# A change to a kernel

A Trainium2 kernel in raw Bass. Each change is traced through the code before it is run; then its result is given, and at the end why.

## The inputs

From the reference program:

~~~python
D_MODEL = 2048
BATCH = 1
SEQ = 256
DEPTH = 1
CHUNK = 64
Q_BLOCK = 128
MIX_WIDTH = D_MODEL
EPS = 1e-6
MLA_HEADS = 8
MLA_Q_LORA = 512
MLA_KV_LORA = 256
MLA_NOPE = 128
MLA_ROPE = 64
MLA_V = 128
ROPE_BASE = 10000.0
SB_HEADS = 8
SB_DIM = 64
FOX_HEADS = 8
FOX_DIM = 64
IN_SIZES = (MLA_Q_LORA, MLA_KV_LORA, MLA_ROPE, 3 * SB_HEADS * SB_DIM, 3 * FOX_HEADS * FOX_DIM, FOX_HEADS)
IN_WIDTH = MLA_Q_LORA + MLA_KV_LORA + MLA_ROPE + 3 * SB_HEADS * SB_DIM + 3 * FOX_HEADS * FOX_DIM + FOX_HEADS
OUT_SIZES = (MLA_HEADS * MLA_V, SB_HEADS * SB_DIM, FOX_HEADS * FOX_DIM)
D_FF = 4 * D_MODEL
kernel_name = 'hybrid_mla_stickbreak_fox_block'
_drawn_inputs = setup_inputs
def setup_inputs(seed: int = 0) -> dict:
    key = jax.random.key(seed)
    ks = jax.random.split(key, 20)
    n = jax.random.normal
    f32 = jnp.float32
    L, D = DEPTH, D_MODEL
    return {
        'x': n(ks[0], (BATCH, SEQ, D), f32),
        'c': n(ks[1], (BATCH, D), f32),
        'w_ada': n(ks[2], (L, D, 6 * D), f32) * (0.5 * D ** -0.5),
        'b_ada': n(ks[3], (L, 6 * D), f32) * 0.01,
        'norm_mix': 1.0 + 0.02 * n(ks[4], (L, D), f32),
        'w_in': n(ks[5], (L, D, IN_WIDTH), f32) * D ** -0.5,
        'q_norm': 1.0 + 0.02 * n(ks[6], (L, MLA_Q_LORA), f32),
        'w_uq': n(ks[7], (L, MLA_Q_LORA, MLA_HEADS * (MLA_NOPE + MLA_ROPE)), f32) * MLA_Q_LORA ** -0.5,
        'kv_norm': 1.0 + 0.02 * n(ks[8], (L, MLA_KV_LORA), f32),
        'w_ukv': n(ks[9], (L, MLA_KV_LORA, MLA_HEADS * (MLA_NOPE + MLA_V)), f32) * MLA_KV_LORA ** -0.5,
        'b_forget': 0.1 * n(ks[10], (L, FOX_HEADS), f32),
        'out_norm': 1.0 + 0.02 * n(ks[11], (L, MIX_WIDTH), f32),
        'w_out': n(ks[12], (L, MIX_WIDTH, D), f32) * MIX_WIDTH ** -0.5,
        'norm_ffn': 1.0 + 0.02 * n(ks[13], (L, D), f32),
        'w_ff1': n(ks[14], (L, D, D_FF), f32) * D ** -0.5,
        'w_ff2': n(ks[15], (L, D_FF, D), f32) * D_FF ** -0.5,
        'final_norm': 1.0 + 0.02 * n(ks[16], (D,), f32),
    }
def setup_inputs(seed=0):
    import zlib
    import numpy as np
    out = dict(_drawn_inputs(seed))
    spreads = {}
    factors = {'b_ada': 2.997,
     'norm_mix': 8.0,
     'q_norm': 8.0,
     'kv_norm': 8.0,
     'b_forget': 8.0,
     'out_norm': 21.845,
     'norm_ffn': 16.76,
     'final_norm': 24.563}
    for name, (base, spread) in spreads.items():
        noise = np.random.default_rng([zlib.crc32(name.encode()), seed]).standard_normal(out[name].shape)
        drawn = base * np.exp(spread * noise) if base else spread * noise
        out[name] = __import__('jax').numpy.asarray(drawn.astype(out[name].dtype))
    for name, factor in factors.items():
        out[name] = (out[name] * factor).astype(out[name].dtype)
    return out
~~~

## The kernel

This version passes the check below. Parts that the changes do not touch are left out, as marked.

~~~python
from contextlib import ExitStack
import numpy as np
import concourse.bass as bass
from concourse import mybir
P = 128
D, S, FF = 2048, 256, 8192
EPS = 1e-6
KT = D // P
H, QL, KVL, NOPE, ROPE, VD = 8, 512, 256, 128, 64, 128
DH = 64
CHUNK, ROPE_BASE = 64, 10000.0
MASKED = -1e30
BW = 512
UK = 2
UC = UK * BW
RING = 4
LOADS = 7
LAG = RING
U_IN = 8 * (KT // UK)
U_UQ, U_UKV = 3 * (QL // P // UK), 4 * (KVL // P // UK)
U_LAT = U_UQ + U_UKV
LAT_ENDS = [1, 3, 5, 6, 7, 8, 9]
U_OUT = (D // BW) * (KT // UK)
HALF = FF // 2 // P
U_FF1 = (FF // 2 // BW) * (KT // UK)
U_FF2 = (D // BW) * (HALF // UK)
B_LAT = U_IN
B_OUT = B_LAT + U_LAT
B_FF = B_OUT + U_OUT
UNITS = B_FF + 2 * (U_FF1 + U_FF2)
ADA = 4
SH_A, SC_A, G_A, SH_M, SC_M, G_M = range(6)
PARTS = (1, 1, 2, 2, 2)
PART_AT = (0, 1, 2, 4, 6, 8)
BLOCKS = 8
V_BLOCKS = (4, 7)
A_GA, A_SHM, A_SCM, A_GM, A_END = 32, 64, 96, 128, 160
WHOLE = 4
A_EARLY = 18
A_X, A_OUT = A_GA + A_EARLY, A_GA + A_EARLY + 48
def ada_of(a):
    if a < A_GA:
        return (SC_A, SH_A)[a % 2], a // 2, None
    if a < A_GM:
        m, half = (a - A_GA, 0) if a < A_X else (a - A_X, 1) if a < A_OUT else (a - A_OUT + A_EARLY, 0)
        return (G_A, SH_M, SC_M)[m // KT], m % KT, half
    pair, side, half = a // 4, a % 2, a % 4 // 2
    return G_M, pair % 8 * 2 + side, half
def ada_part(a):
    return a - A_GA if a < A_X else a - A_X if a < A_OUT else a - A_OUT + A_EARLY
def ada_slot(a):
    return a % WHOLE if a < A_GA else (a - A_GA) % ADA
def ada_round(a):
    return a // WHOLE + 1 if a < A_GA else (a - A_GA) // ADA + 1
def ada_before(a):
    return a - WHOLE if a < A_GA else A_GA - WHOLE + (a - A_GA) // 2 if a < A_GA + ADA else a - ADA
ADA_STOPS = ((4, 4, 5, 6, 7, 8, 8, 9, 10), (10, 11, 12, 12, 13, 14, 15, 16, 16),
             (16, 17, 18, 20, 21, 22, 24, 24, 24), (24, 25, 26, 28, 29, 30, 32, 32, 32),
             (32, 35, 38, 41, 43, 44, 46, 48, 50))
def ada_ahead(u):
    if u < 6:
        return 3 + u
    return min(8 + (8 * (u - 6) + 12) // 13, 16 + max(0, u - 18) // 2) if u < 51 else 32 + 3 * (u - 51) // 2
USE_XS = 0
USE_IN = 1
USE_LST = 37
USE_OUT = 42
USE_FFN = 46
USE_FF1A, USE_FF2A, USE_FF1B, USE_FF2B, USE_END = 47, 55, 59, 67, 71
READY_XS, READY_ROT, READY_FFN, READY_END = 1, 2, 3, 4
R_MIX, R_CQ, R_CKV, R_O, R_FFN = 0, 8, 10, 11, 19
C_C, C_B, C_MIX, C_FFN, C_OUT, C_FIN, C_QN, C_KVN, C_BF, C_ONE, C_ID = np.cumsum(
    [0, D // P, 6 * KT, KT, KT, KT, KT, QL // P, KVL // P, 1, P]).tolist()
C_END = C_ID + P
K_ROT, K_COS, K_SIN, K_TRI, K_NEG, K_SEL, K_BF = np.cumsum([0, P, S, S, P, P, H]).tolist()
K_END = K_BF + 4 * P // 2
F32, F32R, BF16 = mybir.dt.float32, mybir.dt.float32r, mybir.dt.bfloat16
ALU, ACT, AX = mybir.AluOpType, mybir.ActivationFunctionType, mybir.AxisListType
SOFT, HEADS = 2 * H, 3 * H
AT_SB, AT_FX, AT_ML = 0, H, 2 * H
LAT_OF = ((0, 1), (2, 3), (4, 5), (6,), (7,), (8,), (9,))
TURN_LAG, WEIGH_LAG = 2, 3
STEPS = H + SOFT + WEIGH_LAG
OUT_BLOCK = (0, 0, 1, 1, 0, 0, 1, 1, 0, 0, 0, 0, 1, 1, 1, 1) + 8 * (2,) + 8 * (3,)
OUT_K = (0, 1, 0, 1, 2, 3, 2, 3, 4, 5, 6, 7, 4, 5, 6, 7) + 2 * tuple(range(8))
OUT_ENDS = (12, 16, 24, 32)
def ada_at(t):
    if t < H:
        return range(A_X + 7 * t // 2, A_X + 7 * (t + 1) // 2)
    at = lambda i: A_X + 28 + 20 * min(15, i) // 15
    return range(at(t - H), at(t - H + 1))
def ada_out(j):
    at = lambda i: A_OUT + (A_GM - A_OUT) * min(25, max(0, i - 4)) // 25
    return range(at(j), at(j + 1))
T_CQ, T_CKV, T_KR, T_F = 0, 4, 6, 7
def hybrid_block(nc, xt_in, cols_in, consts_in, w_whole, w_ada, weights, out):
    ctx = ExitStack()
    with ctx:
        def sb(name, shape, dt=F32, at=ctx):
            return at.enter_context(nc.sbuf_tensor(name, shape, dt))
        def sem(name):
            return ctx.enter_context(nc.semaphore(name))
# ... lines 103 to 125 left out
            q_nope = sb("q_nope", [P, H, S], F32, r)
            k_nope = sb("k_nope", [P, H, S], F32, r)
            q_rope = sb("q_rope", [P, H // 2, S], F32, r)
            foxA = sb("foxA", [P, S], F32, r)
            foxG = sb("foxG", [P, S], F32, r)
            foxB = sb("foxB", [P, 2, S], F32, r)
# ... lines 132 to 134 left out
            pT = sb("pT", [P, 8, S], F32, r)
            with ExitStack() as v:
                qk = sb("qk", [P, 16, S], F32, v)
# ... lines 138 to 143 left out
            o_tok = sb("o_tok", [P, 2, D], F32, r)
# ... lines 145 to 164 left out
        def scratch(t):
            return t[:, :, :].rearrange("p a b -> p (a b)")
        probs = [scratch(tmp)[:, i * 384:i * 384 + 384] for i in range(2)]
        ps = [ctx.enter_context(nc.psum_tensor(f"ps{i}", [P, 4, 512], F32)) for i in range(2)]
# ... lines 169 to 173 left out
        hi_done = sem("hi_done")
        lo_pool, lo_vec = sem("lo_pool"), sem("lo_vec")
# ... lines 176 to 190 left out
        mean_done, root_done, rstd_ready = sem("mean_done"), sem("root_done"), sem("rstd_ready")
        t_ready = sem("t_ready")
        op_hi, op_lo = sem("op_hi"), sem("op_lo")
        relu_done, relu2, squared = sem("relu_done"), sem("relu2"), sem("squared")
        act_hi, act_lo = sem("act_hi"), sem("act_lo")
        part_done = sem("part_done")
        rope_term, rope_done = sem("rope_term"), sem("rope_done")
        forget_step = sem("forget_step")
        neg_f_ready = sem("neg_f_ready")
        fox_filled = sem("fox_filled")
        fox_b_ready = sem("fox_b_ready")
        q_scaled = sem("q_scaled")
        kr_term, kr_turned, rope_turned, latent_read = sem("kr_term"), sem("kr_turned"), sem("rope_turned"), sem("latent_read")
        newton, first_newton = sem("newton"), sem("first_newton")
        warm_ready = sem("warm_ready")
        ln_step = sem("ln_step")
        scores_done = sem("scores_done")
        abs_done, exp_done, ln_done = sem("abs_done"), sem("exp_done"), sem("ln_done")
        softplus_done, sums_done, stick_ready = sem("softplus_done"), sem("sums_done"), sem("stick_ready")
        max_done = sem("max_done")
        probs_ready, probs_turned, probs_copied = sem("probs_ready"), sem("probs_turned"), sem("probs_copied")
        out_ready, out_read = sem("out_ready"), sem("out_read")
        out_squared, out_summed = sem("out_squared"), sem("out_summed")
        head_step, head_ln, head_scaled = sem("head_step"), sem("head_ln"), sem("head_scaled")
        normed, normed_mla, out_turned = sem("normed"), sem("normed_mla"), sem("out_turned")
        c_back = sem("c_back")
        result_ready = sem("result_ready")
        block = ctx.enter_context(nc.Block())
        def split(use):
            if USE_OUT <= use < USE_FFN:
                return (ps[1][:, 2:4, :], ps[0][:, 2:4, :])[(use - USE_OUT) % 2]
            if use < USE_OUT:
                return ps[0][:, 2 * (use % 2):2 * (use % 2) + 2, :]
            return ps[use % 2][:, 0:2, :]
        def quarters(banks):
            return banks.rearrange("p b (h t) -> p (b h) t", h=2)
        def set_of(use):
            return quarters(split(use))
        latents = ps[0][:, 0:2, :]
        def in_use(p, b):
            return USE_IN + 8 * p + b + (1 if USE_IN + 8 * p + b >= USE_LST else 0)
        def lo_ready(u):
            return (lo_pool, u + 1) if u < B_FF else (lo_vec, u - B_FF + 1)
        crep_all = ps[1][:, :, :].rearrange("p b n -> p (b n)")
        crep_ps = [crep_all[:, h * D // 2:(h + 1) * D // 2] for h in range(2)]
        def part_dest(b):
            if b in V_BLOCKS:
                return v_sb[:, :, :] if b == V_BLOCKS[0] else v_fx[:, :, :]
            if b < 2:
                return pT[:, 4 * b:4 * b + 4, :]
            at = 4 * (b - 2) - (4 if b > V_BLOCKS[0] else 0)
            return qk[:, at:at + 4, :]
        def part_psum(b, use):
            return split(use) if b in V_BLOCKS else set_of(use)
        def ada_in_part(p, b):
            return range(ADA_STOPS[p][b], ADA_STOPS[p][b + 1])
        def ada_room(a):
            slot = ada_slot(a)
            if a >= A_GA:
                return ada[:, slot, :]
            return (ada if slot < 2 else ada_more)[:, slot % 2 * 2:slot % 2 * 2 + 2, :].rearrange("p s n -> p (s n)")
        def ada_landed(a):
            return (whole_full if a < A_GA else ada_full)[ada_slot(a)]
        def scaled(n):
            return n - 16 if n >= R_FFN else n - 8
        def z_bank(i):
            return (ps[0][:, 2, :], ps[0][:, 3, :], ps[1][:, 0, :])[i % 3]
        def score_bank(j):
            return (ps[0][:, 2, :], ps[0][:, 3, :], ps[0][:, 0, :])[j % 3]
        def out_group(j):
            return j // 4 if j < H else 2 + (j - H) // 2
        def group_bank(g):
            return ps[1][:, g % 2, :]
        def soft_place(j):
            return AT_FX + j
        def late_bank(pair):
            return ps[0][:, 1, :] if pair < 4 else ps[0][:, pair % 2, :]
        @block.sync
        def _(sp):
            def load_unit(u):
                slot = u % LOADS
                if u >= LOADS:
                    sp.wait_ge(*lo_ready(u - LOADS))
                sp.dma_start(raw[:, slot, :, :].rearrange("p k n -> p (k n)"),
                             weights[u, :, :]).then_inc(raw_full[slot], 16)
            def load_ada(a):
                if a >= WHOLE:
                    sp.wait_ge(ada_done, ada_before(a) + 1)
                sp.dma_start(ada_room(a), w_whole[a, :, :] if a < A_GA else w_ada[a - A_GA, :, :])\
                    .then_inc(ada_landed(a), 16)
            sp.dma_start(cols[:, :], cols_in).then_inc(ld_cols, 16)
            load_ada(0)
            for b in range(4):
                sp.dma_start(xT[:, 4 * b:4 * b + 4, :].rearrange("p k t -> p (k t)"),
                             xt_in[:, 4 * b * S:(4 * b + 4) * S]).then_inc(ld_x[b], 16)
            ahead = 1
            for u in range(U_IN + LOADS + 1):
                if u == 48:
                    sp.dma_start(consts[:, 0:K_END], consts_in).then_inc(ld_const, 16)
                while ahead < min(ada_ahead(u), A_X + ADA - 1):
                    load_ada(ahead)
                    ahead += 1
                load_unit(u)
            u = U_IN + LOADS + 1
            for t in range(STEPS):
                while ahead < ada_at(t).stop + ADA:
                    load_ada(ahead)
                    ahead += 1
                for _ in LAT_OF[t] if t < len(LAT_OF) else ():
                    load_unit(u)
                    u += 1
            load_unit(u)
            u += 1
            for j in range(U_OUT):
                load_unit(u)
                u += 1
                while ahead < ada_out(j).stop + ADA:
                    load_ada(ahead)
                    ahead += 1
            for j in range(UNITS - u):
                load_unit(u + j)
                if j % 2 == 1 and A_GM + j // 2 + ADA < A_END:
                    load_ada(A_GM + j // 2 + ADA)
            for j in range(4):
                sp.wait_ge(result_ready, 4 * j + 4)
                src = (tmp, tmp2, sq, ssq)[j]
                sp.dma_start(out[:, 4 * j * S:(4 * j + 4) * S], scratch(src)).then_inc(ld_out, 16)
            sp.wait_ge(ld_out, 64)
        @block.scalar
        def _(sc):
            def hi(u):
                sc.wait_ge(raw_full[u % LOADS], 16 * (u // LOADS + 1))
                if u >= RING:
                    sc.wait_ge(unit_used, u - RING + 1)
                sc.activation(w_hi[:, u % RING, :, :], raw[:, u % LOADS, :, :], ACT.Copy).then_inc(hi_done, 1)
            def square(blocks, it, blk, added):
                sc.wait_ge(x_new, 4 * blocks + 8 * it)
                if added:
                    sc.wait_ge(ssq_done, added)
                sc.activation(sq[:, :, :], xT[:, blk:blk + 4, :], ACT.Square).then_inc(sq_done, 1)
            def square_tiles(blocks, added):
                sc.wait_ge(ssq_done, added)
                for n in range(4):
                    sc.wait_ge(x_new, 4 * blocks - 3 + n)
                    sc.activation(sq[:, n, :], xT[:, KT - 4 + n, :], ACT.Square).then_inc(sq_done, 1)
            def rough(n, halves=1):
                sc.wait_ge(mean_done, n)
                sc.activation(y0[:, 0:halves, :], rstd[:, 0:halves, :], ACT.Ln).then_inc(ln_step, 1)
                sc.wait_ge(ln_step, n)
                sc.activation(y0[:, 0:halves, :], y0[:, 0:halves, :], ACT.Exp, scale=-0.5).then_inc(root_done, 1)
            def mix_operand(j):
                sc.wait_ge(gain_ready, j + 1)
                sc.wait_ge(*((xn_first, j + 1) if j < 2 else (xn_rest, j // 2)))
                if j >= 2:
                    sc.wait_ge(op_lo, j - 1)
                else:
                    sc.wait_ge(psum_ready, READY_XS)
# ... lines 348 to 353 left out
                sc.activation(hT[:, 2 * j:2 * j + 2, 0, :], tmp[:, 2 * (j % 2):2 * (j % 2) + 2, :],
                              ACT.Copy).then_inc(op_hi, 1)
            def operand_hi(n, dst, bias):
                sc.wait_ge(t_ready, scaled(n) + 1)
                t = tmp[:, 2 * (n % 2):2 * (n % 2) + 2, :]
                if bias is None:
                    sc.activation(dst[:, :, 0, :], t, ACT.Copy).then_inc(op_hi, 1)
                else:
                    sc.activation(dst[:, 0, 0, :], t[:, 0, :], ACT.Identity, bias=bias[:, 0:1])
                    sc.activation(dst[:, 1, 0, :], t[:, 1, :], ACT.Identity, bias=bias[:, 1:2]).then_inc(op_hi, 1)
# ... lines 364 to 375 left out
            for p, n in enumerate(PARTS):
                for b in range(BLOCKS):
# ... lines 378 to 380 left out
                    if p == 0:
                        sc.wait_ge(unit_used, b + 1)
                        sc.activation(part_dest(b), part_psum(b, in_use(0, b)), ACT.Copy).then_inc(part_done, 1)
                        sc.wait_ge(part_done, b + 1)
                        sc.sem_inc(psum_free, 1)
                    if p == 0 and b == 5:
# ... lines 387 to 393 left out
                    elif b == 2:
                        sc.wait_ge(part_done, 8 * p + 2)
                        sc.activation(sq[:, :, :], pT[:, T_CQ:T_CQ + 4, :], ACT.Square).then_inc(sq_done, 1)
                        sc.activation(tmp2[:, 0:2, :], pT[:, T_CKV:T_CKV + 2, :], ACT.Square).then_inc(sq_done, 1)
                    elif b == 4:
                        sc.wait_ge(forget_step, 1)
                        sc.activation(fl, fx, ACT.Abs).then_inc(forget_step, 1)
                        sc.wait_ge(forget_step, 2)
                        sc.activation(fl, fl, ACT.Exp, scale=-1.0).then_inc(forget_step, 1)
                        sc.wait_ge(forget_step, 3)
                        sc.activation(fl, fl, ACT.Ln, bias=cols[0:H, C_ONE:C_ONE + 1]).then_inc(forget_step, 1)
                        sc.wait_ge(part_done, 8 * p + 3)
                        sc.activation(qk[:, 0:4, :], qk[:, 0:4, :], ACT.Copy, scale=DH ** -0.5).then_inc(q_scaled, 1)
                        rough(2, halves=2)
                    elif b == 5:
                        operand_hi(R_CQ, lat[:, 0:2, :, :], None)
                        operand_hi(R_CQ + 1, lat[:, 2:4, :, :], None)
                    elif b == 6:
                        operand_hi(R_CQ + 2, lat[:, 4:6, :, :], None)
                    elif b == 7:
                        sc.wait_ge(part_done, 8 * p + 6)
                        sc.activation(qk[:, 8:12, :], qk[:, 8:12, :], ACT.Copy, scale=DH ** -0.5).then_inc(q_scaled, 1)
            dests = [q_nope[:, 0:4, :], q_nope[:, 4:8, :], rope_raw[:, :, :], k_nope[:, 0:4, :],
                     k_nope[:, 4:8, :], v_mla[:, :, 0:BW], v_mla[:, :, BW:2 * BW]]
            def read_latent(n):
                sc.wait_ge(unit_used, B_LAT + LAT_OF[n][-1] + 1)
                src = latents if n >= 5 else quarters(latents)
                sc.activation(dests[n], src, ACT.Copy, scale=(NOPE + ROPE) ** -0.5 if n < 3 else 1.0)\
                    .then_inc(latent_read, 1)
            def soft_parts(i):
                e = el[:, i % 2, :]
                sc.wait_ge(scores_done, i + 1)
                if i >= 2:
                    sc.wait_ge(softplus_done, i - 1)
                sc.activation(e, z_bank(i)[:, 0:3 * P], ACT.Abs).then_inc(abs_done, 1)
                sc.wait_ge(abs_done, i + 1)
                sc.activation(e, e, ACT.Exp, scale=-1.0).then_inc(exp_done, 1)
                sc.wait_ge(exp_done, i + 1)
                sc.activation(e, e, ACT.Ln, bias=cols[:, C_ONE:C_ONE + 1]).then_inc(ln_done, 1)
            def stick_probs(i):
                sc.wait_ge(sums_done, i + 1)
                if i >= 2:
                    sc.wait_ge(out_ready, i - 1)
                sc.activation(pt[:, i % 2, :], z_bank(i)[:, 0:3 * P], ACT.Exp).then_inc(stick_ready, 1)
            def soft_probs(j):
                p, at, s = probs[j % 2], soft_place(j), score_bank(j)
                sc.wait_ge(max_done, 2 * j + 2)
                if j >= 2:
                    sc.wait_ge(probs_turned, j - 1)
                if j == 0:
                    sc.wait_ge(psum_ready, READY_ROT)
                    sc.wait_ge(rope_term, 1)
                sc.activation(p[:, 0:P], s[:, 0:P], ACT.Exp, bias=mx[:, j, 0:1], accum_out=row[:, 0, at:at + 1])
                sc.activation(p[:, P:3 * P], s[:, P:3 * P], ACT.Exp, bias=mx[:, j, 1:2],
                              accum_out=row[:, 1, at:at + 1]).then_inc(probs_ready, 1)
            def copy_pt(j):
                sc.wait_ge(probs_turned, j + 1)
                sc.wait_ge(out_ready, H - 1 + j)
                sc.activation(pt[:, j % 2, :], score_bank(j)[:, 0:3 * P], ACT.Copy).then_inc(probs_copied, 1)
            def square_outputs(n):
                sc.wait_ge(out_read, (2, 4, 6, 8)[n])
                if n:
                    sc.wait_ge(out_summed, n)
                else:
                    sc.wait_ge(rope_done, 2)
                c = (H * VD, H * VD + H * DH, 0, H * VD // 2)[n]
                sc.activation(scratch(tmp2).rearrange("p (q c) -> p q c", q=2), o_tok[:, :, c:c + BW],
                              ACT.Square).then_inc(out_squared, 1)
            def head_rough(n, at, count):
                sc.wait_ge(head_step, (1, 5, 9)[n])
                sc.activation(hy[:, :, at:at + count], hss[:, :, at:at + count], ACT.Ln).then_inc(head_ln, 1)
                sc.wait_ge(head_ln, 2 * n + 1)
                sc.activation(hy[:, :, at:at + count], hy[:, :, at:at + count], ACT.Exp, scale=-0.5).then_inc(head_ln, 1)
            def out_hi(pair):
                sc.wait_ge(out_turned, pair + 1)
                for k in range(2):
                    kt = (2 * pair + k + 8) % KT
                    dst = oT[:, kt - 8, 0, :] if pair < 4 else hT[:, kt, 0, :]
                    ins = sc.activation(dst, late_bank(pair)[:, k * S:(k + 1) * S], ACT.Copy,
                                        scale=cols[:, C_OUT + kt:C_OUT + kt + 1])
                ins.then_inc(op_hi, 1)
            for t in range(STEPS):
# ... lines 476 to 484 left out
                if t == 3:
                    sc.wait_ge(forget_step, 6)
                    sc.activation(foxG[32:32 + H, :], foxA[0:H, :], ACT.Copy, scale=-1.0).then_inc(neg_f_ready, 1)
                if 0 <= t - H - 1 < SOFT:
                    soft_probs(t - H - 1)
# ... lines 490 to 512 left out
            sc.wait_ge(c_kept, 1)
            sc.activation(crep_ps[0], c_rep[:, 0:D // 2], ACT.Copy).then_inc(c_back, 1)
            for j in range(4, 7):
                hi(B_OUT + LAG + j)
# ... lines 517 to 531 left out
            for half in range(2):
                base = B_FF + half * (U_FF1 + U_FF2)
                use1 = (USE_FF1A, USE_FF1B)[half]
                for it in range(4):
                    for b in range(2):
# ... lines 537 to 542 left out
                        sc.activation(act[:, 4 * b + 8 * it:4 * b + 8 * it + 4, 0, :], tmp2[:, :, :],
                                      ACT.Copy).then_inc(act_hi, 1)
                def down(it, last=False):
                    for b in range(2):
                        for j in range(16):
                            if not (last and b == 1 and j >= 16 - LAG):
                                hi(base + U_FF1 + LAG + 32 * it + 16 * b + j)
                        if last and b == 1:
                            square_tiles(12, 6)
                        elif half == 1:
                            square(8 + b + 1, it, 4 * b + 8 * it, 3 + b + 2 * it)
# ... lines 554 to 561 left out
        def _(gp):
            def add_squares(n):
                gp.wait_ge(sq_done, n)
                gp.tensor_tensor(ssq[:, :, :], ssq[:, :, :], sq[:, :, :], ALU.add).then_inc(ssq_done, 1)
            def lo(u):
                slot = u % RING
                gp.wait_ge(hi_done, u + 1)
                gp.tensor_tensor(w_lo[:, slot, :, :], raw[:, u % LOADS, :, :], w_hi[:, slot, :, :].bitcast(F32),
                                 ALU.subtract).then_inc(lo_pool, 1)
            gp.memset(pT[:, 0, :], 1.0).then_inc(warm_ready, 1)
            y, t, r = y0[:, 0, :], tmp2[:, 0, :], rstd[:, 0, :]
            gp.wait_ge(root_done, 1)
            gp.tensor_tensor(t, y, y, ALU.mult).then_inc(first_newton, 1)
            gp.wait_ge(first_newton, 1)
            gp.tensor_tensor(t, t, r, ALU.mult).then_inc(first_newton, 1)
            gp.wait_ge(first_newton, 2)
            gp.tensor_scalar(t, t, -0.5, 1.5, ALU.mult, ALU.add).then_inc(first_newton, 1)
            gp.wait_ge(first_newton, 3)
            gp.tensor_tensor(r, t, y, ALU.mult).then_inc(rstd_ready, 1)
            gp.wait_ge(rstd_ready, 1)
            for k in range(2):
                gp.tensor_tensor(xn[:, 2 * k:2 * k + 2, :], xT[:, 2 * k:2 * k + 2, :],
                                 rstd[:, 0, :].unsqueeze(1).to_broadcast([P, 2, S]), ALU.mult).then_inc(xn_first, 1)
            for u in range(U_IN + 4):
                lo(u)
            gp.wait_ge(unit_used, U_IN)
            gp.memset(foxA[:, :], 0.0).then_inc(fox_filled, 1)
            gp.memset(foxG[:, :], 0.0).then_inc(fox_filled, 1)
            gp.wait_ge(fox_filled, 2)
            gp.memset(foxA[32:32 + H, :], 1.0).then_inc(fox_filled, 1)
            gp.wait_ge(fox_filled, 3)
            gp.memset(foxG[0:H, :], 1.0).then_inc(fox_filled, 1)
            gp.wait_ge(fox_filled, 4)
            def fox_operand(n):
                if n >= 2:
                    gp.wait_ge(scores_done, H + n - 1)
                gp.tensor_scalar(foxB[:, n % 2, :], foxG[:, :], consts[:, K_SEL + n:K_SEL + n + 1], None,
                                 ALU.mult).then_inc(fox_b_ready, 1)
            cos4 = consts[:, K_COS:K_COS + S].unsqueeze(1).to_broadcast([P, 4, S])
            for v in range(4, 10):
                lo(B_LAT + v)
            gp.wait_ge(neg_f_ready, 1)
            fox_operand(0)
            fox_operand(1)
            gp.wait_ge(latent_read, 3)
            gp.tensor_tensor(q_rope[:, :, :], rope_raw[:, :, :], cos4, ALU.mult).then_inc(rope_term, 1)
            for v in range(10, 10 + LAG):
                lo(B_LAT + v)
            gp.wait_ge(rope_turned, 1)
            gp.wait_ge(rope_term, 1)
            gp.tensor_tensor(q_rope[:, :, :], q_rope[:, :, :], tmp2[:, :, :], ALU.add).then_inc(rope_done, 1)
            for n in range(2, H):
                fox_operand(n)
            for n, at in enumerate((AT_SB, AT_FX)):
                gp.wait_ge(head_scaled, n + 1)
                for q in range(2):
                    o = o_tok[:, q, H * VD + n * BW:H * VD + (n + 1) * BW].rearrange("p (h d) -> p h d", d=DH)
                    gp.tensor_tensor(o, o, hss[:, q, at:at + H].unsqueeze(2).to_broadcast([P, H, DH]),
                                     ALU.mult).then_inc(normed, 1)
            for j in range(U_OUT - LAG):
# ... lines 622 to 633 left out
        def _(ve):
            def lo(u):
                slot = u % RING
                ve.wait_ge(hi_done, u + 1)
                ve.tensor_tensor(w_lo[:, slot, :, :], raw[:, u % LOADS, :, :], w_hi[:, slot, :, :].bitcast(F32),
                                 ALU.subtract).then_inc(lo_vec, 1)
# ... lines 640 to 660 left out
            def mean(use, bank, half, width):
                return ve.tensor_scalar(rstd[:, half, :], ps[use % 2][:, bank, 0:S], 1.0 / width, EPS,
                                        ALU.mult, ALU.add)
            def invert(n, halves=1):
                y, t, r = y0[:, 0:halves, :], tmp2[:, 0:halves, :], rstd[:, 0:halves, :]
                ve.wait_ge(root_done, n)
                ve.scalar_tensor_tensor(out=t, in0=y, scalar=-0.5, in1=y, op0=ALU.mult,
                                        op1=ALU.mult).then_inc(newton, 1)
                ve.wait_ge(newton, 2 * n - 3)
                ve.tensor_tensor(t, t, r, ALU.mult).then_inc(newton, 1)
                ve.wait_ge(newton, 2 * n - 2)
                ve.scalar_tensor_tensor(out=r, in0=t, scalar=1.5, in1=y, op0=ALU.add,
                                        op1=ALU.mult).then_inc(rstd_ready, 1)
                ve.wait_ge(rstd_ready, n)
            def make_gain(g, c, k0, n, last):
                ve.wait_ge(ada_done, last + 1)
                ve.tensor_tensor(gain[:, k0:k0 + n], mod[:, g, k0:k0 + n], cols[:, c + k0:c + k0 + n],
                                 ALU.mult).then_inc(gain_ready, 1)
            def slot_of(n):
                return tmp[:, 2 * (n % 2):2 * (n % 2) + 2, :]
            def scaled_pair(n, src, g, half):
                if n >= 2:
                    ve.wait_ge(op_lo, n - 1)
                for k in range(2):
                    ins = ve.scalar_tensor_tensor(out=slot_of(n)[:, k, :], in0=src[:, k, :], scalar=g[:, k:k + 1],
                                                  in1=rstd[:, half, :], op0=ALU.mult, op1=ALU.mult)
                ins.then_inc(t_ready, 1)
            def operand_lo(n, dst, bias):
                ve.wait_ge(op_hi, n + 1)
                if bias is None:
                    ve.tensor_tensor(dst[:, :, 1, :], slot_of(n), dst[:, :, 0, :].bitcast(F32),
                                     ALU.subtract).then_inc(op_lo, 1)
                else:
                    for k in range(2):
                        ins = ve.scalar_tensor_tensor(out=dst[:, k, 1, :], in0=slot_of(n)[:, k, :],
                                                      scalar=bias[:, k:k + 1], in1=dst[:, k, 0, :].bitcast(F32),
                                                      op0=ALU.add, op1=ALU.subtract)
                    ins.then_inc(op_lo, 1)
            def norm_t(r0, j):
                scaled_pair(r0 + j, xT[:, 2 * j:2 * j + 2, :], gain[:, 2 * j:2 * j + 2], 0)
            def norm_lo(r0, shift, j):
                operand_lo(r0 + j, hT[:, 2 * j:2 * j + 2, :, :], mod[:, shift, 2 * j:2 * j + 2])
            def add_block(p, b):
                use, dst = in_use(p, b), part_dest(b)
                if p == 1 and b == 0:
                    ve.wait_ge(psum_free, USE_IN + 9)
                ve.wait_ge(part_done, 8 if p == 1 else 8 * (p - 1) + b + 1)
                ve.wait_ge(unit_used, 8 * PART_AT[p] + PARTS[p] * (b + 1))
                ve.tensor_tensor(dst, dst, part_psum(b, use), ALU.add).then_inc(part_done, 1)
                ve.wait_ge(part_done, 8 * p + b + 1)
                ve.sem_inc(psum_free, 1)
            def gate_block(use, used, step, blocks, blk, g, it):
                ve.wait_ge(unit_used, used + step * it)
                for n in range(4):
                    x = xT[:, blk + n, :]
                    ins = ve.scalar_tensor_tensor(out=x, in0=set_of(use)[:, n, :], scalar=mod[:, g, blk + n:blk + n + 1],
                                                  in1=x, op0=ALU.mult, op1=ALU.add).then_inc(x_new, 1)
                ve.wait_ge(x_new, 4 * blocks + 4 + 8 * it)
                ve.sem_inc(psum_free, 1)
# ... lines 720 to 732 left out
            def mix_gain(j):
                ve.wait_ge(ada_done, 4 * j + 4)
                for k in range(2 * j, 2 * j + 2):
                    ins = ve.tensor_scalar(gain[:, k:k + 1], mod[:, SC_A, k:k + 1],
                                           cols[:, C_MIX + k:C_MIX + k + 1], None, ALU.mult)
                ins.then_inc(gain_ready, 1)
            def mix_lo(j):
                ve.wait_ge(op_hi, j + 1)
                ve.tensor_tensor(hT[:, 2 * j:2 * j + 2, 1, :], tmp[:, 2 * (j % 2):2 * (j % 2) + 2, :],
                                 hT[:, 2 * j:2 * j + 2, 0, :].bitcast(F32), ALU.subtract).then_inc(op_lo, 1)
            def latent_means():
                banks = split(USE_LST)
# ... lines 745 to 750 left out
                ve.wait_ge(ld_const, 16)
                ve.tensor_tensor(sp[:, 0, 0:S], pT[:, T_KR, :], consts[:, K_COS:K_COS + S], ALU.mult).then_inc(kr_term, 1)
                ve.wait_ge(kr_turned, 1)
                ve.tensor_tensor(sp[:, 1, 0:S], banks[:, 1, 0:S], consts[:, K_SIN:K_SIN + S],
                                 ALU.mult).then_inc(kr_term, 1)
                ve.wait_ge(kr_term, 2)
                ve.sem_inc(psum_free, 1)
                ve.tensor_tensor(pT[:, T_KR, :], sp[:, 0, 0:S], sp[:, 1, 0:S], ALU.add).then_inc(rope_done, 1)
            def normed_tiles(b):
                ve.tensor_tensor(xn[:, 4 * b:4 * b + 4, :], xT[:, 4 * b:4 * b + 4, :],
                                 rstd[:, 0, :].unsqueeze(1).to_broadcast([P, 4, S]), ALU.mult).then_inc(xn_rest, 1)
# ... lines 762 to 821 left out
            def softplus(i):
                ve.wait_ge(ln_done, i + 1)
                if i >= 2:
                    ve.wait_ge(sums_done, i - 1)
                ve.scalar_tensor_tensor(out=sp[:, i % 2, :], in0=z_bank(i)[:, 0:3 * P], scalar=0.0,
                                        in1=el[:, i % 2, :], op0=ALU.max, op1=ALU.add).then_inc(softplus_done, 1)
            def soft_max(j):
                s = score_bank(j)
                ve.wait_ge(scores_done, H + j + 1)
                ve.tensor_reduce(mx[:, j, 0:1], s[:, 0:P], AX.X, ALU.max, negate=True).then_inc(max_done, 1)
                ve.tensor_reduce(mx[:, j, 1:2], s[:, P:3 * P], AX.X, ALU.max, negate=True).then_inc(max_done, 1)
            def read_group(n):
                ready, src, c, heads = ((4, ps[1][:, 1, :], H * VD, 4), (8, ps[1][:, 1, :], H * VD + 4 * DH, 4),
                                        (12, group_bank(0), H * VD + H * DH, 4),
                                        (16, group_bank(1), H * VD + H * DH + 4 * DH, 4),
                                        (18, group_bank(2), 0, 2), (20, group_bank(3), 2 * VD, 2),
                                        (22, group_bank(4), 4 * VD, 2), (24, group_bank(5), 6 * VD, 2))[n]
                ve.wait_ge(out_ready, ready)
                ve.tensor_copy(o_tok[:, :, c:c + 2 * P].rearrange("p q (h d) -> p h q d", h=heads),
                               src.rearrange("p (h q d) -> p h q d", h=heads, q=2))\
                    .then_inc(out_read, 1)
            def sum_outputs(n):
                at, heads = ((AT_SB, 8), (AT_FX, 8), (AT_ML, 4), (AT_ML + 4, 4))[n]
                ve.wait_ge(out_squared, n + 1)
                ve.tensor_reduce(hss[:, :, at:at + heads],
                                 scratch(tmp2).rearrange("p (q h d) -> p q h d", q=2, h=heads), AX.X,
                                 ALU.add).then_inc(out_summed, 1)
            def head_mean(n, at, count, feats):
                h, r, t = hss[:, :, at:at + count], row[:, :, at:at + count], ht[:, :, at:at + count]
                ve.scalar_tensor_tensor(out=t, in0=r, scalar=EPS, in1=r, op0=ALU.mult,
                                        op1=ALU.mult).then_inc(head_step, 1)
                ve.wait_ge(head_step, n)
                return ve.scalar_tensor_tensor(out=h, in0=h, scalar=1.0 / feats, in1=t, op0=ALU.mult, op1=ALU.add)
            def head_newton(n, at, count):
                h, y, t = hss[:, :, at:at + count], hy[:, :, at:at + count], ht[:, :, at:at + count]
                ve.wait_ge(head_ln, (n // 4) * 2 + 2)
                ve.scalar_tensor_tensor(out=t, in0=y, scalar=-0.5, in1=y, op0=ALU.mult,
                                        op1=ALU.mult).then_inc(head_step, 1)
                ve.wait_ge(head_step, n + 1)
                ve.tensor_tensor(t, t, h, ALU.mult).then_inc(head_step, 1)
                ve.wait_ge(head_step, n + 2)
                ve.scalar_tensor_tensor(out=h, in0=t, scalar=1.5, in1=y, op0=ALU.add,
                                        op1=ALU.mult).then_inc(head_scaled, 1)
            def out_lo(pair):
                ve.wait_ge(op_hi, R_O + pair + 1)
                for k in range(2):
                    kt = (2 * pair + k + 8) % KT
                    dst = oT[:, kt - 8, :, :] if pair < 4 else hT[:, kt, :, :]
                    ins = ve.scalar_tensor_tensor(
                        out=dst[:, 1, :], in0=late_bank(pair)[:, k * S:(k + 1) * S],
                        scalar=cols[:, C_OUT + kt:C_OUT + kt + 1], in1=dst[:, 0, :].bitcast(F32),
                        op0=ALU.mult, op1=ALU.subtract)
                ins.then_inc(op_lo, 1)
            for t in range(STEPS):
                todo = list(ada_at(t))
# ... lines 877 to 894 left out
                if t == H + 4:
                    sum_outputs(0)
                    ve.wait_ge(out_summed, 1)
                    h = hss[:, :, AT_SB:AT_SB + H]
                    ve.tensor_scalar(h, h, 1.0 / DH, EPS, ALU.mult, ALU.add).then_inc(head_step, 1)
                if t == H + 7 or t == H + 11:
                    read_group(2 + (t - H - 7) // 4)
# ... lines 902 to 905 left out
                if t == H + 13:
                    sum_outputs(1)
                    ve.wait_ge(out_summed, 2)
                    head_mean(4, AT_FX, H, DH).then_inc(head_step, 1)
                if t == H + 14:
                    head_newton(5, AT_FX, H)
# ... lines 912 to 932 left out
            def gate_out(b):
                gate_block(USE_OUT + b, B_OUT + OUT_ENDS[b], 0, b, 4 * b, G_A, 0)
# ... lines 935 to 979 left out
                def down(it, last=False):
                    for b in range(2):
                        for j in range(16):
                            if not (last and b == 1 and j >= 16 - LAG):
                                lo(base + U_FF1 + LAG + 32 * it + 16 * b + j)
                        gate_block(use2 + b + 2 * it, base + U_FF1 + 16 * b + 16, 32, 4 + 4 * half + b,
                                   4 * b + 8 * it, G_M, it)
# ... lines 987 to 1000 left out
        def _(pe):
            def take(use):
                if use >= 1:
                    pe.wait_ge(psum_free, use)
# ... lines 1005 to 1037 left out
            def product(u0, units, use, rhs, kt0, ready, turned=False):
                take(use)
                for j in range(units):
                    (turned_unit if turned else unit)(u0 + j, split(use), rhs, kt0 + UK * j, ready(j), j == 0,
                                                      j == units - 1)
            def residual_sums(use, bank, added, squares):
                s = ps[use % 2][:, bank, 0:S]
                pe.wait_ge(ssq_done, added)
                for k in range(4):
                    pe.matmul(s, ones, ssq[:, k, :], start=(k == 0), stop=False)
                for k in range(4):
                    pe.wait_ge(sq_done, squares + k + 1)
                    ins = pe.matmul(s, ones, sq[:, k, :], start=False, stop=(k == 3))
                ins.then_inc(psum_ready, 1)
            def keep_warm(n):
                for _ in range(n):
                    pe.matmul(ps[0][:, 3, 0:S], pT[:, 0, 0:P], pT[:, 0, :], start=True, stop=True)
# ... lines 1055 to 1071 left out
            for p, n in enumerate(PARTS):
                for b in range(BLOCKS):
                    product(8 * PART_AT[p] + n * b, n, in_use(p, b), hT, 2 * PART_AT[p],
                            lambda j: (op_lo, PART_AT[p] + j + 1), turned=b in V_BLOCKS)
                    if p + 1 == len(PARTS) and b == 3:
# ... lines 1077 to 1088 left out
                        pe.wait_ge(ld_const, 16)
                        pe.matmul(banks[:, 1, 0:S], consts[:, K_ROT:K_ROT + P], pT[:, T_KR, :], start=True,
                                  stop=True).then_inc(kr_turned, 1)
            def latent(n):
                if n:
                    pe.wait_ge(latent_read, n)
                else:
                    pe.wait_ge(psum_free, USE_OUT)
                units = LAT_OF[n]
                for j, v in enumerate(units):
                    (turned_unit if n >= 5 else unit)(B_LAT + v, latents, lat, (0 if n < 3 else 4) + UK * j,
                                                      (op_lo, R_CQ + j + 1 if n < 3 else R_CKV + 1),
                                                      j == 0, j == len(units) - 1)
            def rotate_queries():
                pe.wait_ge(latent_read, 7)
                for b in range(2):
                    ins = pe.matmul(latents[:, b, :], consts[:, K_ROT:K_ROT + P],
                                    rope_raw[:, 2 * b:2 * b + 2, :], start=True, stop=True)
                ins.then_inc(psum_ready, 1)
            def stick_scores(i):
                z, tile, r = z_bank(i), i // 2, DH * (i % 2)
                q, k = qk[r:r + DH, tile, :], qk[r:r + DH, 4 + tile, :]
                if i >= 3:
                    pe.wait_ge(stick_ready, i - 2)
                if i == 0:
                    pe.wait_ge(q_scaled, 1)
                    pe.wait_ge(psum_free, USE_OUT + 1)
                if i == 2:
                    pe.wait_ge(ada_done, A_X)
                pe.matmul(z[:, 0:S], k[:, 0:P], q, start=True, stop=False, skip_group_check=True)
                pe.matmul(z[:, S:S + P], k[:, P:S], q[:, P:S], start=False, stop=False, skip_group_check=True)
                pe.matmul(z[:, 0:P], ident16, mask_sb, start=False, stop=False, skip_group_check=True)
                pe.matmul(z[:, S:S + P], ident16, mask_sb, start=False, stop=True,
                          skip_group_check=True).then_inc(scores_done, 1)
            def stick_sums(i):
                z, e = z_bank(i), sp[:, i % 2, :]
                triangle, minus = consts[:, K_TRI:K_TRI + P], consts[:, K_NEG:K_NEG + P]
                pe.wait_ge(softplus_done, i + 1)
                pe.matmul(z[:, 0:S], triangle, e[:, 0:S], start=False, stop=False, skip_group_check=True)
                pe.matmul(z[:, P:S], minus, e[:, S:S + P], start=False, stop=False, skip_group_check=True)
                pe.matmul(z[:, S:S + P], triangle, e[:, S:S + P], start=False, stop=True,
                          skip_group_check=True).then_inc(sums_done, 1)
            def weigh(o, p, v, d):
                pe.matmul(o[:, 0:d], p[:, 0:P], v[:, 0, :], start=True, stop=True)
                pe.matmul(o[:, d:2 * d], p[:, P:2 * P], v[:, 0, :], start=True, stop=False)
                return pe.matmul(o[:, d:2 * d], p[:, 2 * P:3 * P], v[:, 1, :], start=False, stop=True)
            def stick_weigh(i):
                pe.wait_ge(stick_ready, i + 1)
                if i == 4:
                    pe.wait_ge(out_read, 1)
                at = i % 4 * 2 * DH
                weigh(ps[1][:, 1, at:at + 2 * DH], pt[:, i % 2, :], v_sb[:, :, i * DH:(i + 1) * DH],
                      DH).then_inc(out_ready, 1)
            def soft_scores(j):
                s = score_bank(j)
                n, tile, r = j % H, j % H // 2, DH * (j % 2)
                if j < 2:
                    pe.wait_ge(stick_ready, H - 1 + j)
                    pe.wait_ge(q_scaled, 2)
                elif j == 2:
                    pe.wait_ge(rope_turned, 1)
                else:
                    pe.wait_ge(probs_copied, j - 2)
                if j == H:
                    pe.wait_ge(rope_done, 2)
                if j < H:
                    pe.wait_ge(fox_b_ready, n + 1)
                    terms = [(qk[r:r + DH, 8 + tile, :], qk[r:r + DH, 12 + tile, :]), (foxA[:, :], foxB[:, n % 2, :])]
                else:
                    terms = [(q_nope[:, n, :], k_nope[:, n, :]), (q_rope[r:r + DH, tile, :], pT[r:r + DH, T_KR, :])]
                mask = mask_fox if j < H else mask_mla
                for q in range(2):
                    for m, (lhs, rhs) in enumerate(terms):
                        pe.matmul(s[:, q * P:(2 * q + 1) * P], lhs[:, q * P:(q + 1) * P], rhs[:, 0:(q + 1) * P],
                                  start=q == 0 and m == 0, stop=False, skip_group_check=True)
                    ins = pe.matmul(s[:, 2 * q * P:(2 * q + 1) * P], ident16, mask, start=False, stop=q == 1,
                                    skip_group_check=True)
                ins.then_inc(scores_done, 1)
            def turn(j):
                pe.wait_ge(probs_ready, j + 1)
                for b in range(3):
                    ins = pe.transpose(score_bank(j)[:, b * P:(b + 1) * P], probs[j % 2][:, b * P:(b + 1) * P], ident)
                ins.then_inc(probs_turned, 1)
            def soft_weigh(j):
                g, n, d = out_group(j), j % H, DH if j < H else VD
                v = v_fx if j < H else v_mla
                first = j % (4 if j < H else 2) == 0
                at = 0 if first else j % (4 if j < H else 2) * 2 * d
                pe.wait_ge(probs_copied, j + 1)
                if first:
                    pe.wait_ge(out_read, 1 + g)
                weigh(group_bank(g)[:, at:at + 2 * d], pt[:, j % 2, :], v[:, :, n * d:(n + 1) * d],
                      d).then_inc(out_ready, 1)
            def out_turn(pair):
                if pair < 4:
                    pe.wait_ge(normed, 2 * (pair // 2) + 2)
                    if pair:
                        pe.wait_ge(op_lo, R_O + pair)
                else:
                    pe.wait_ge(normed_mla, pair - 3)
                    pe.wait_ge(op_lo, R_O + pair - 1)
                for k in range(2):
                    kt = (2 * pair + k + 8) % KT
# ... lines 1192 to 1195 left out
            def out_unit(j):
                b, k = OUT_BLOCK[j], OUT_K[j]
                if k == 0:
                    take(USE_OUT + b)
                if j == 0:
                    pe.wait_ge(ada_done, A_OUT)
                if j == 2:
                    pe.wait_ge(probs_copied, SOFT)
                unit(B_OUT + j, split(USE_OUT + b), oT if k < 4 else hT, 2 * (k % 4), (op_lo, R_O + k + 1),
                     k == 0, k == 7)
# ... lines 1206 to 1246 left out
def feature_columns(v):
    return np.asarray(v).reshape(-1, P).T
# ... lines 1249 to 1268 left out
def units_of(w):
    k, n = w.shape
    return w.reshape(k // (UK * P), UK, P, n // BW, BW).transpose(3, 0, 2, 1, 4).reshape(-1, P, UC)
def kernel(x, c, w_ada, b_ada, norm_mix, w_in, q_norm, w_uq, kv_norm, w_ukv, b_forget,
# ... lines 1273 to 1299 left out
    for at, v in ((C_B, a(b_ada)[0]), (C_MIX, a(norm_mix)[0]), (C_FFN, a(norm_ffn)[0]),
                  (C_OUT, a(out_norm)[0]), (C_FIN, final_norm), (C_QN, a(q_norm)[0]), (C_KVN, a(kv_norm)[0])):
# ... lines 1302 to 1311 left out
    aps = [nc.dram_tensor(f"in_{n}", v.shape, F32, kind="ExternalInput").ap() for n, v in arrays.items()]
    y = nc.dram_tensor("y", (P, KT * S), F32, kind="ExternalOutput").ap()
# ... lines 1314 to 1318 left out
~~~

## The check

Each version is built for the chip and then run in the instruction-level simulator with its race detector on. The run must end, and the outputs must be finite and agree with the reference within bounds. A version can fail by a data race, a semaphore race, a deadlock, NaN or inf, wrong values, a read of memory that it has not written, or a refusal by the build. The simulator fills memory that was never written with NaN and refuses most reads of bytes that still belong to an earlier tile. The race detector takes semaphore waits and drains, with what follows from them, as order. Queue order serves between TensorE's matmuls and transposes, except in the row-tile case below; on another engine it does not order a compute instruction's write after an earlier compute instruction's read, whatever the distance. It also counts as data races, when nothing orders them, two engines on one PSUM bank and 32-partition quadrant, reads included; two matmuls from different row tiles of one tiling mode into one bank and quadrant; and two Pool instructions in which different Q7 cores both read or both write the same 16 partitions, the cores being counted from each operand's start partition. A wait on an engine's compute instruction covers its earlier compute instructions. Most reads of SBUF or PSUM bytes last written under another tensor's name are refused, padding included.

## Change 1, to the kernel above

~~~diff
--- before.py
+++ after.py
@@ -203,6 +203,7 @@
         kr_term, kr_turned, rope_turned, latent_read = sem("kr_term"), sem("kr_turned"), sem("rope_turned"), sem("latent_read")
         newton, first_newton = sem("newton"), sem("first_newton")
         warm_ready = sem("warm_ready")
+        k_copied, k_zeroed, kr_padded = sem("k_copied"), sem("k_zeroed"), sem("kr_padded")
         ln_step = sem("ln_step")
         scores_done = sem("scores_done")
         abs_done, exp_done, ln_done = sem("abs_done"), sem("exp_done"), sem("ln_done")
@@ -265,6 +266,10 @@
             return AT_FX + j
         def late_bank(pair):
             return ps[0][:, 1, :] if pair < 4 else ps[0][:, pair % 2, :]
+        def sb_keys(i):
+            return (o_tok[:, 0, i // 2 * S:(i // 2 + 1) * S] if i % 2 else qk[:, 4 + i // 2, :])
+        def fx_keys(n):
+            return (o_tok[:, 1, n // 2 * S:(n // 2 + 1) * S] if n % 2 else qk[:, 12 + n // 2, :])
         @block.sync
         def _(sp):
             def load_unit(u):
@@ -408,11 +413,17 @@
                     elif b == 5:
                         operand_hi(R_CQ, lat[:, 0:2, :, :], None)
                         operand_hi(R_CQ + 1, lat[:, 2:4, :, :], None)
+                        sc.wait_ge(part_done, 8 * p + 4)
+                        sc.activation(o_tok[DH:P, 0, 0:4 * S], qk[DH:P, 4:8, :].rearrange("p a b -> p (a b)"),
+                                      ACT.Copy).then_inc(k_copied, 1)
                     elif b == 6:
                         operand_hi(R_CQ + 2, lat[:, 4:6, :, :], None)
                     elif b == 7:
                         sc.wait_ge(part_done, 8 * p + 6)
                         sc.activation(qk[:, 8:12, :], qk[:, 8:12, :], ACT.Copy, scale=DH ** -0.5).then_inc(q_scaled, 1)
+                        sc.wait_ge(part_done, 8 * p + 7)
+                        sc.activation(o_tok[DH:P, 1, 0:4 * S], qk[DH:P, 12:16, :].rearrange("p a b -> p (a b)"),
+                                      ACT.Copy).then_inc(k_copied, 1)
             dests = [q_nope[:, 0:4, :], q_nope[:, 4:8, :], rope_raw[:, :, :], k_nope[:, 0:4, :],
                      k_nope[:, 4:8, :], v_mla[:, :, 0:BW], v_mla[:, :, BW:2 * BW]]
             def read_latent(n):
@@ -584,6 +595,9 @@
                                  rstd[:, 0, :].unsqueeze(1).to_broadcast([P, 2, S]), ALU.mult).then_inc(xn_first, 1)
             for u in range(U_IN + 4):
                 lo(u)
+            gp.wait_ge(k_copied, 1)
+            gp.memset(qk[DH:P, 4:8, :], 0.0).then_inc(k_zeroed, 1)
+            gp.memset(o_tok[0:DH, 0, 0:4 * S], 0.0).then_inc(k_zeroed, 1)
             gp.wait_ge(unit_used, U_IN)
             gp.memset(foxA[:, :], 0.0).then_inc(fox_filled, 1)
             gp.memset(foxG[:, :], 0.0).then_inc(fox_filled, 1)
@@ -592,6 +606,15 @@
             gp.wait_ge(fox_filled, 3)
             gp.memset(foxG[0:H, :], 1.0).then_inc(fox_filled, 1)
             gp.wait_ge(fox_filled, 4)
+            gp.wait_ge(k_copied, 2)
+            gp.memset(qk[DH:P, 12:16, :], 0.0).then_inc(k_zeroed, 1)
+            gp.memset(o_tok[0:DH, 1, 0:4 * S], 0.0).then_inc(k_zeroed, 1)
+            gp.wait_ge(rope_done, 1)
+            gp.wait_ge(op_lo, R_CKV + 1)
+            for n in range(2):
+                r = DH * n
+                gp.tensor_copy(pT[r:r + DH, n, :], pT[r:r + DH, T_KR, :]).then_inc(kr_padded, 1)
+                gp.memset(pT[DH - r:P - r, n, :], 0.0).then_inc(kr_padded, 1)
             def fox_operand(n):
                 if n >= 2:
                     gp.wait_ge(scores_done, H + n - 1)
@@ -1106,11 +1129,12 @@
                                     rope_raw[:, 2 * b:2 * b + 2, :], start=True, stop=True)
                 ins.then_inc(psum_ready, 1)
             def stick_scores(i):
-                z, tile, r = z_bank(i), i // 2, DH * (i % 2)
-                q, k = qk[r:r + DH, tile, :], qk[r:r + DH, 4 + tile, :]
+                z = z_bank(i)
+                q, k = qk[:, i // 2, :], sb_keys(i)
                 if i >= 3:
                     pe.wait_ge(stick_ready, i - 2)
                 if i == 0:
+                    pe.wait_ge(k_zeroed, 2)
                     pe.wait_ge(q_scaled, 1)
                     pe.wait_ge(psum_free, USE_OUT + 1)
                 if i == 2:
@@ -1141,7 +1165,9 @@
                       DH).then_inc(out_ready, 1)
             def soft_scores(j):
                 s = score_bank(j)
-                n, tile, r = j % H, j % H // 2, DH * (j % 2)
+                n, tile = j % H, j % H // 2
+                if j == 0:
+                    pe.wait_ge(k_zeroed, 4)
                 if j < 2:
                     pe.wait_ge(stick_ready, H - 1 + j)
                     pe.wait_ge(q_scaled, 2)
@@ -1151,11 +1177,12 @@
                     pe.wait_ge(probs_copied, j - 2)
                 if j == H:
                     pe.wait_ge(rope_done, 2)
+                    pe.wait_ge(kr_padded, 4)
                 if j < H:
                     pe.wait_ge(fox_b_ready, n + 1)
-                    terms = [(qk[r:r + DH, 8 + tile, :], qk[r:r + DH, 12 + tile, :]), (foxA[:, :], foxB[:, n % 2, :])]
+                    terms = [(qk[:, 8 + tile, :], fx_keys(n)), (foxA[:, :], foxB[:, n % 2, :])]
                 else:
-                    terms = [(q_nope[:, n, :], k_nope[:, n, :]), (q_rope[r:r + DH, tile, :], pT[r:r + DH, T_KR, :])]
+                    terms = [(q_nope[:, n, :], k_nope[:, n, :]), (q_rope[:, tile, :], pT[:, n % 2, :])]
                 mask = mask_fox if j < H else mask_mla
                 for q in range(2):
                     for m, (lhs, rhs) in enumerate(terms):
~~~

### Trace

1. The diff, hunk by hunk.
- New semaphores `k_copied`, `k_zeroed`, `kr_padded`.
- `sb_keys(i)`, `fx_keys(n)`: odd heads read `o_tok[:, 0 or 1, tile*256:(tile+1)*256]`, even heads read `qk[:, 4+tile]` or `qk[:, 12+tile]`.
- ScalarE, last part (p = 4): at b = 5 it copies `qk[64:128, 4:8]` to `o_tok[64:128, 0, 0:1024]`; at b = 7 it copies `qk[64:128, 12:16]` to `o_tok[64:128, 1, 0:1024]`.
- Pool: after `k_copied` 1, memsets of `qk[64:128, 4:8]` and `o_tok[0:64, 0, 0:1024]`.
- Pool: after `k_copied` 2, the same for `qk[64:128, 12:16]` and `o_tok[0:64, 1, 0:1024]`; then copies and memsets into `pT[:, 0]`, `pT[:, 1]`.
- `stick_scores` and `soft_scores`: 128-row operands, waits on `k_zeroed` 2 and 4, `kr_padded` 4.

2. Do the ScalarE copies read finished keys? `part_dest`: b = 3 gives `at` = 4, so `qk[4:8]`; b = 5 gives 8; b = 6 gives 16 − 4 = 12. `add_block(4, b)` raises `part_done` to 32 + b + 1. Block 3 is 36 = `8 * p + 4`; block 6 is 39 = `8 * p + 7`. Both waits match their blocks.

3. Can the waits be met? The copy at b = 7 needs `add_block(4, 6)`, which needs `unit_used` 48 + 14 = 62, so `lo(61)`; Pool's loop `range(U_IN + 4)` covers that before any new wait. Pool now stalls ahead of `lo(B_LAT + 4)` on `rope_done` 1 (`latent_means`, use 37, during part 4) and `op_lo` 11, which follows `operand_hi(R_CQ + 2, …)` at b = 6. Neither needs unit 68. No cycle shows; the position of that `operand_lo` call on VectorE is left out.

4. Arithmetic. Even head: keys in rows 0–63, zeros in 64–127, so the odd head's query rows contribute nothing. Odd head: the reverse, in `o_tok`. Rope term: n = 0 writes `pT[0:64, 0]` and zeroes `pT[64:128, 0]`; n = 1 writes `pT[64:128, 1]` and zeroes `pT[DH - 64:P - 64]` = rows 0–63. `j % 2` equals `n % 2`. All 128 rows of each operand are written, and the zeros meet finite queries.

5. Overwriting `pT[:, 0:2]`. The last readers are VectorE's `scaled_pair` for n = 8, and ScalarE's Square at b = 2. `op_lo` 11 comes from VectorE after `op_hi` 11, and that `operand_hi` is later on ScalarE than the Square. A wait on an engine's compute instruction covers its earlier compute instructions, so both readers are behind `gp.wait_ge(op_lo, R_CKV + 1)`. `keep_warm` also reads `pT[:, 0]`; its call sites are left out, and calls before the products are covered by `gp.wait_ge(unit_used, U_IN)`.

6. Lifetime of the odd stick keys, `o_tok[:, 0, 0:1024]`. `read_group(0)` and `(1)` write columns 1024–1535, groups 2 and 3 write 1536–2047: disjoint. `read_group(4)` writes columns 0–255 after `out_ready` 18, from `soft_weigh(9)`, a TensorE instruction later than every `stick_scores` and every `soft_scores(j < 8)`. That wait closes the write-after-read for both halves of `o_tok`.

7. Does `o_tok` share bytes with something live? `qk` sits under `with ExitStack() as v:` at deeper indent; `o_tok = sb("o_tok", [P, 2, D], F32, r)` comes after that block closes. The scope is therefore released before `o_tok` is allocated, so `o_tok` can take the bytes of `qk` and the left-out tensors of lines 138–143. `qk` is 16 × 256 × 4 = 16384 bytes; `o_tok` is 2 × 2048 × 4 = 16384 bytes. The Trainium skill does not say where the allocator places it.

8. Do the waits of the passing code fit such an overlay? Suppose `o_tok` starts where `qk` starts.
- `o_tok[:, 0, 0:1024]` = `qk[0:4]`, stick queries.
- `o_tok[:, 0, 1024:2048]` = `qk[4:8]`, stick keys.
- `o_tok[:, 1, 0:1024]` = `qk[8:12]`, fox queries.
- `o_tok[:, 1, 1024:2048]` = `qk[12:16]`, fox keys.

`read_group(0)` writes `o_tok[:, :, 1024:1280]`, which would include `qk[12]`, the keys of fox heads 0 and 1. It must finish early: `stick_weigh(4)` waits `out_read` 1, `stick_probs(6)` waits `out_ready` 5, and `soft_scores(0)` waits `stick_ready` 7. So `read_group(0)` lands before `soft_scores(0)` reads `qk[12]`. The passing version would then be broken. A same-start overlay is ruled out.

9. Correction to step 7: the printed indent shows only that `o_tok` is outside the `v` block, not which bytes it takes. Other statements may lie in lines 138–143, such as a tensor that reuses the `v` range and is written later than `qk` dies, or tensors that come first. Test with a shifted overlay. `read_group(0)` writes bytes 4096–5119 and 12288–13311 of `o_tok` before any fox score, and before the scores of stick head 7. At that time `qk[8:16]` (bytes 8192–16383) is live. With `o_tok` starting d bytes after `qk`, the first range must avoid 8192–16383: d + 5120 ≤ 8192 or d + 4096 ≥ 16384. The second needs d + 12288 ≥ 16384, so d ≥ 4096; together d ≥ 12288. `rope_raw` does not settle this. For 12288 ≤ d < 16384 an overlap with `qk[12:16]` remains arithmetically possible, but needs a 12 KiB tensor allocated between; `oT` (8 × 2 × 256 × 4 = 16384 bytes), written in `out_hi` after `out_turned`, would fill the `qk` range exactly. The lines deciding this are left out.

10. If `oT` or similar covers `qk`, can `o_tok` cover the rest of scope `v`? The values `v_sb`, `v_fx` (4096 bytes each) and `v_mla` (8192) total 16384, but `read_group(0)` precedes `stick_weigh(4)` and later weighs; its ranges would hit live values. `lat`, `hT` or `xn` are other candidates: the passing code first writes `o_tok` after `out_ready` 4, while the new writes begin in part 4, when `hT` is still read up to `unit_used` 64 and `lat` is being written at b = 5 and 6. Reuse of such bytes by `o_tok` may have been safe late and may be unsafe now. The printed lines neither show nor exclude it.

11. Pool neighbours. The Trainium skill, GPSIMD Engine Reference, warns that consecutive Pool instructions do not order the Q7 cores. The check counts cores from each operand's start partition. `memset(pT[64:128, 0])` and `tensor_copy(pT[64:128, 1], …)` both write from partition 64, with cores 0–3 on partitions 64–127; the row 0–63 instructions use cores 0–3 on partitions 0–63: the same core per partition group. Against the 128-partition instructions the count differs: `memset(foxG[:, :])` puts cores 4–7 on partitions 64–127, directly after `memset(qk[DH:P, 4:8])` wrote those partitions with cores 0–3, and `gp.wait_ge(unit_used, U_IN)` is a TensorE count that does not cover `k_zeroed`. Likewise `lo(B_LAT + 4)` writes all 128 partitions of `w_lo` and reads `raw` right after the copy from `pT[64:128, T_KR]`, with no wait on `kr_padded`.

12. Does the passing code guard that pattern? It does: `gp.wait_ge(fox_filled, 3)` stands between `foxA[32:40]` and `foxG[0:8]`, and `fox_filled` 4 before `lo`, although the tensors are disjoint. Those waits fit a rule by partition rather than by byte. The new `memset(qk[DH:P, 4:8])` follows `lo(67)`, which writes `w_lo` on partitions 64–127 with cores 4–7; `k_copied` 1 does not cover `lo_pool` 68.

13. Weighing. Counts, values and deadlock close. The overlay of steps 9–10 is possible but unseen. The Pool pair `lo(67)` and `memset(qk[DH:P, 4:8])`, different cores writing partitions 64–127 with no wait between, stands on every schedule and comes first. The forecast is a data race.

Verdict before the run: it fails with a data race (chance of passing: 12 in 100).

### Result

The version failed with a data race.

~~~text
RaceCondition: Serialization hazard (Pool instruction with Q7 core 4 writing SBUF partitions 64-79 then Pool instruction with Q7 core 0 writing SBUF partitions 64-79): the earlier instruction is Pool instruction #80 and engine Pool is only synchronized with Pool instructions through #76 when the current instruction issues; two Q7 cores both reading, or both writing, the same 16 SBUF partitions at the same time can corrupt data and hang the Pool engine (seen on trn2 hardware). Make the Pool engine wait for the earlier instruction's completion before it issues the current one.
Earlier instruction:
I-2865 :  PL TensorTensor wait:S[hi_done]>=68 out=[dt.float32r@w_lo_set+3072:[[4096, 128], [1, 1024]]] in=[dt.float32@raw_set+4096:[[7168, 128], [1, 1024]], dt.float32@w_hi_set+3072:[[4096, 128], [1, 1024]]] op=AluOpType.subtract  update:S[lo_pool]++1
Current instruction:
I-2867 :  PL Memset wait:S[k_copied]>=1 out=[dt.float32@qk_set+263168:[[4096, 64], [1, 1024]]] mode=Const constant=0  update:S[k_zeroed]++1
~~~

## Trying a fix

Step 12 found it: Pool #80, `lo(67)`, has core 4 on partitions 64-79; `memset(qk[DH:P, 4:8])` puts core 0 there, Pool covered only through #76. Step 11 names two further unguarded switches, before `foxA` and before `lo(B_LAT + 4)`. Each needs a completion wait.

~~~diff
--- before.py
+++ after.py
@@ -597,6 +597,8 @@
                 lo(u)
             gp.wait_ge(k_copied, 1)
+            gp.wait_ge(lo_pool, U_IN + 4)
             gp.memset(qk[DH:P, 4:8, :], 0.0).then_inc(k_zeroed, 1)
             gp.memset(o_tok[0:DH, 0, 0:4 * S], 0.0).then_inc(k_zeroed, 1)
+            gp.wait_ge(k_zeroed, 2)
             gp.wait_ge(unit_used, U_IN)
             gp.memset(foxA[:, :], 0.0).then_inc(fox_filled, 1)
@@ -616,4 +618,5 @@
                 gp.tensor_copy(pT[r:r + DH, n, :], pT[r:r + DH, T_KR, :]).then_inc(kr_padded, 1)
                 gp.memset(pT[DH - r:P - r, n, :], 0.0).then_inc(kr_padded, 1)
+            gp.wait_ge(kr_padded, 4)
             def fox_operand(n):
                 if n >= 2:
~~~

`lo_pool` is 68 after `lo(67)`, `k_zeroed` is 2 after the first two key memsets, and `kr_padded` is 4 after the rope loop. Every count comes from an earlier Pool instruction, so no wait can block for good. `fox_filled` 4 already guards the second key memset, and the half-height instructions share one core mapping. What remains is the unseen placement of `o_tok`, whose early writes could hit live bytes; that keeps the chance below certainty. Chance of passing: 74 in 100.

The patched version passed the check.

The run confirms that three completion waits close every pair that the check tracks in the simulator; no chip ran it. They are real order, so the fault is cured, with all of the change kept. Given up is the Pool overlap at those points. No run tested the second and third wait alone. The fix text's "Step 11 names two further unguarded switches, before `foxA`" misquotes it: step 11 names `foxG`, though `foxA` comes first.

## Why change 1 failed

The rule comes from the check and the message: two Pool instructions in which different cores both read or both write the same 16 partitions must be ordered by a wait or an explicit drain that covers the earlier one's completion, whatever the bytes. Here both write. `k_copied` 1 is a ScalarE count, and nothing that ScalarE had waited for by then covers `lo(67)`: by the message, Pool was synchronized only through its instruction #76. In the kernel before the change, `lo(67)` was followed by the 128-partition memset of `foxA`, with the same cores per partition.

The message reports corruption and hangs on trn2.

The trace in hindsight. Steps 12 and 13 decided it.

Step 9's bound d ≥ 12288 holds for the case it states, `o_tok` starting after `qk`: d ≤ 3072 clears the first range but not the second, which needs d ≥ 4096. The step leaves `o_tok` below `qk` untested.

Step 11 is false in "directly after": the memsets of `o_tok[0:DH, 0, 0:4 * S]` and `foxA[:, :]` lie between `memset(qk[DH:P, 4:8])` and `memset(foxG[:, :])`, so `foxA` is the first 128-partition writer there. In the same way a memset of `pT[0:64, 1]` lies between the copy from `pT[64:128, T_KR]` and `lo(B_LAT + 4)`. Step 12's first example is false as well: `foxA[32:40]` and `foxG[0:8]` share no partition, so `fox_filled` 3 guards nothing between those two; it covers `foxA[32:40]` ahead of `lo`, and that does fit the rule.

Steps 7–10 rested on left-out allocation lines. The patched version keeps the same early `o_tok` writes, so the overlay doubt is closed in the simulator.

To carry over. When a change adds a Pool instruction whose operand starts at a nonzero partition, count cores from each operand's start partition against the Pool instructions before and after it. Check that a wait or an explicit drain separates any pair in which different cores both read or both write the same 16 partitions, even for disjoint tensors. The wait may be on the earlier instruction's own semaphore, or on another engine's count if that engine had itself waited for the earlier instruction to complete.
